# A change to a kernel

A Trainium2 kernel in raw Bass. Each change is traced through the code before it is run; then its result is given, and at the end why.

## The inputs

From the reference program:

~~~python
D_MODEL = 2048
BATCH = 1
SEQ = 512
DEPTH = 1
DEC_BATCH = 8
DEC_SEQ = 4
PAST_LEN = 1024
PAGE_SIZE = 128
N_HEADS = 8
N_KV_HEADS = 2
GQA = N_HEADS // N_KV_HEADS
HEAD_DIM = 128
ATTN_W = N_HEADS * HEAD_DIM
KV_W = N_KV_HEADS * HEAD_DIM
GATE_COLS = 3 * N_HEADS
BLOCK_CMP = 32
STRIDE_CMP = 16
CMP_HID = 256
SEL_BLOCK = 64
TOP_N = 16
WINDOW = 512
Q_BLOCK = 128
CONV_CH = D_MODEL - ATTN_W
CONV_W = 31
IN_COLS = ATTN_W + 6 * KV_W + GATE_COLS + 2 * CONV_CH
D_FF = 5632
FFN_CONV_W = 3
N_MEM = 256
MEM_HEADS = 4
MEM_HEAD_DIM = 128
MEM_W = MEM_HEADS * MEM_HEAD_DIM
ATTN_SCALE = HEAD_DIM ** -0.5
MEM_SCALE = MEM_HEAD_DIM ** -0.5
EPS = 1e-6
kernel_name = 'hymba_nsa_conformer_step'
~~~

The reference program's inputs, by name, type and shape:

~~~text
x_prompt: float32 [1, 512, 2048]
x_sample: float32 [8, 4, 2048]
cache_k_cmp: float32 [1, 80, 128, 2, 128]
cache_v_cmp: float32 [1, 80, 128, 2, 128]
cache_k_sel: float32 [1, 80, 128, 2, 128]
cache_v_sel: float32 [1, 80, 128, 2, 128]
cache_k_win: float32 [1, 8, 512, 2, 128]
cache_v_win: float32 [1, 8, 512, 2, 128]
state_conv: float32 [1, 8, 30, 1024]
state_ffn_conv: float32 [1, 8, 2, 5632]
cache_mem_k: float32 [1, 8, 256, 4, 128]
cache_mem_v: float32 [1, 8, 256, 4, 128]
page_table: int32 [8, 8]
mem_prompt: float32 [1, 256, 2048]
norm_mix_g: float32 [1, 2048]
w_in: float32 [1, 2048, 4632]
b_gate: float32 [1, 24]
cmp_k_pe: float32 [1, 32, 128]
cmp_k_w1: float32 [1, 4096, 256]
cmp_k_b1: float32 [1, 256]
cmp_k_w2: float32 [1, 256, 128]
cmp_v_pe: float32 [1, 32, 128]
cmp_v_w1: float32 [1, 4096, 256]
cmp_v_b1: float32 [1, 256]
cmp_v_w2: float32 [1, 256, 128]
conv_w: float32 [1, 31, 1024]
conv_b: float32 [1, 1024]
conv_ln_g: float32 [1, 1024]
conv_ln_b: float32 [1, 1024]
grp_norm_attn_g: float32 [1, 1024]
grp_norm_conv_g: float32 [1, 1024]
w_out: float32 [1, 2048, 2048]
norm_mem_g: float32 [1, 2048]
mem_norm_g: float32 [1, 2048]
w_mq: float32 [1, 2048, 512]
w_mk: float32 [1, 2048, 512]
w_mv: float32 [1, 2048, 512]
w_mo: float32 [1, 512, 2048]
norm_ffn_g: float32 [1, 2048]
w_ffn_gate: float32 [1, 2048, 5632]
w_ffn_up: float32 [1, 2048, 5632]
ffn_conv_w: float32 [1, 3, 5632]
ffn_conv_b: float32 [1, 5632]
w_ffn_down: float32 [1, 5632, 2048]
norm_final_g: float32 [2048]
~~~

## The kernel

This version passes the check below. Parts that the changes do not touch are left out, as marked.

~~~python
from contextlib import ExitStack
import numpy as np
import concourse.bass as bass
from concourse import mybir
F32 = mybir.dt.float32
I32 = mybir.dt.int32
ALU = mybir.AluOpType
ACT = mybir.ActivationFunctionType
AX_X = mybir.AxisListType.X
ds = bass.ds
P = 128
D = 2048
KT = D // P
SEQ = 512
NB, NT = 8, 4
SAMP = NB * NT
TOK = SEQ + SAMP
HALF = TOK // 2
QB = SEQ // P
HEADS, KV, GQA, DH = 8, 2, 4, 128
ATT = HEADS * DH
KVW = KV * DH
GATES = 3 * HEADS
CCH = D - ATT
CT = CCH // P
# ... lines 26 to 34 left out
BLK, STR, HID = 32, 16, 256
# ... lines 36 to 47 left out
T_Q, T_KC, T_VC, T_KS, T_VS, T_KW, T_VW = 0, 8, 10, 12, 14, 16, 18
N_QKV = 20
# ... lines 50 to 52 left out
PRODUCTS = 7
# ... lines 54 to 80 left out
    def __init__(self, eng, sem, base=0):
        self.eng, self.sem, self.n = eng, sem, base
# ... lines 83 to 90 left out
def hybrid_step(nc, A, O):
    _, CONST_AT, _ = constants()
    NCONST = max(b for _, b in CONST_AT.values())
    with ExitStack() as ctx:
        def sb(name, shape, dt=F32):
            return ctx.enter_context(nc.sbuf_tensor(name, shape, dt))
        def sem(name):
            return ctx.enter_context(nc.semaphore(name))
        XR = sb("xT_region_b", [P, 2 * KT * TOK + 32])
        XT = XR[:, 0:KT * TOK].rearrange("p (a b) -> p a b", a=KT)
        RB = XR[:, KT * TOK + 32:]
        SPILL = nc.dram_tensor("residual_spill", (P, KT * TOK), F32, kind="Internal").ap()
        RC = sb("region_c", [P, N_QKV * TOK])
        RF = sb("region_f", [P, KT * TOK])
        RING = sb("weight_ring", [P, 4, 2048])
        VT = sb("v_tok", [P, 5, 4, DH])
        CST = sb("consts", [P, NCONST])
        ONES = sb("ones", [P, P])
        CONVP = sb("convp", [P, CT, 35])
# ... lines 110 to 122 left out
        PS = ctx.enter_context(nc.psum_tensor("ps", [P, 8, 512], F32))
# ... lines 124 to 132 left out
        def flat(t, off, *shape, rows=P):
            n = int(np.prod(shape))
            v = t[0:rows, off:off + n]
            names = "abcd"[:len(shape)]
            if len(shape) == 1:
                return v
            return v.rearrange(f"p ({' '.join(names)}) -> p {' '.join(names)}", **dict(zip(names, shape)))
# ... lines 140 to 143 left out
        HTL = flat(RB, 0, KT, TOK)
        C = flat(RC, 0, N_QKV, TOK)
        MIX = flat(RF, 0, KT, TOK)
# ... lines 147 to 163 left out
        KX = [[(flat(XR, 0, STR - 1, 2, WIDE), 0, STR - 1), (flat(RF, 1536, 1, 2, WIDE), STR - 1, STR)],
              [(flat(XR, STR * 2 * WIDE, STR, 2, PAIRS), 0, STR)]]
        def kx_at(half, l):
            rows, l0, _ = KX[half][l >= STR - 1 and half == 0]
            return rows[:, l - l0]
        EXA = EX[:, :, :].rearrange("p a b -> p (a b)")
        SUMR = [EXA[:, HID * s:HID * (s + 1)] for s in range(3)]
# ... lines 171 to 178 left out
        VC = flat(RF, 0, 2 * SEG, DH)
        VCP = flat(RF, 2048, KV, DH)
        PGS = [flat(RF, 2304 + 1024 * s, 4, KVW) for s in range(2)]
# ... lines 182 to 187 left out
        s_gain = [sem("gained_by_act"), sem("gained_by_dve")]
        s_xsq = sem("first_squares_ready")
# ... lines 190 to 194 left out
        s_slab = [sem(f"slab_loaded{j}") for j in range(4)]
        s_used = [sem(f"slab_used{j}") for j in range(4)]
        s_ps = [sem(f"psum_pair_read{j}") for j in range(4)]
        s_tr = sem("transposed")
# ... lines 199 to 211 left out
        s_sg = sem("glu_sigmoid")
        s_u = sem("glu_gated")
        s_cv = sem("conv_tile_done")
        s_cvl = sem("conv_own")
        s_mu = sem("ln_centered")
# ... lines 217 to 222 stand in the diff
        jobs, total = {}, 0
        for name, n in (("x", 20), ("vec", 1), ("conv", 1), ("state", 4), ("cmpp", 1),
                        ("gate", 1), ("ucap", 4), ("gsmp", 1), ("kvtok", 10), ("pages", 12), ("kvlast", 5), ("cmp", 60), ("attn", 48),
                        ("s_cmp", 4), ("s_win", 2 * NB), ("s_sel", 4 * NB), ("s_p", 8), ("s_o", 4),
                        ("memr", 8), ("memk", 2), ("mp", 8), ("ms", 2 * NB), ("msp", 1),
# ... lines 228 to 230 left out
        def end_of(name):
            names = list(jobs)
            k = names.index(name)
            return jobs[names[k + 1]] if k + 1 < len(names) else total
        def turned(eng, upto):
            for p in range(2):
# ... lines 237 to 243 stand in the diff
            ffn_plan.append((f0, n, g, g + n))
            g += n + 8
            f0 += n
        FFN_PAIRS = g
        OUT_TICKS = 4 * OUT_PAIRS
        FFN_TICKS = OUT_TICKS + sum(7 * n + 32 for n in FFN_CHUNKS)
        NRM, c = {}, 0
        for k, (name, n) in enumerate((("mix", 0), ("lnmu", 8), ("lnvar", 8), ("gconv", 8), ("gattn", 8),
                                       ("mem", 0), ("ffn", 0))):
            NRM[name] = (k, c, n)
            c += n
        ROOTS = {n: k - (k > 1) for n, (k, _, _) in NRM.items()}
        HBASE, c = {}, 0
        for name, n in (("mix", 16), ("gconv", 8), ("gattn", 8), ("mem", 16), ("ffn", 16)):
# ... lines 258 to 266 left out
        for p_ in range(4):
            for l in range(STR):
                if l % 2 == 0 and p_ < 3:
                    PAGE_AT[8 * p_ + 8 + l // 2] = c
                    c += 2
                if l == 3 and p_:
                    W2_AT[p_ - 1] = c
# ... lines 274 to 279 stand in the diff
        def kv_stored(kk):
            return 16 * sum(kv_stores(j) for j in range(kk) if j % 3 == kk % 3)
        SQ = [EX[:, k, 0:TOK] for k in range(2)]
        def bank(k):
            return PS[:, 6 + k % 2, :]
        def x_bank(k):
            return PS[:, (k - jobs["x"]) % 8, :]
        def x_job(k):
            tt, m = divmod(k - jobs["x"], 4)
# ... lines 289 to 293 left out
        def conv_job(k):
            return [(CONVP[:, :, :].rearrange("p a b -> p (a b)"), bank(k)[:, 0:CT * 35])]
# ... lines 296 to 302 left out
        def kvtok_job(k):
            kk = k - jobs["kvtok"] if k < end_of("kvtok") else 10 + k - jobs["kvlast"]
            m, tt = divmod(kk, 5)
            n = P if tt < 4 else SAMP
            src = bank(k).rearrange("p (a d) -> p a d", a=4)
            out = [(KVR[kk % 3][0:n], src[0:n])]
            if m:
                out.append((VT[0:n, tt, 2 * m - 2:2 * m, :], src[0:n, 2:4]))
            return out
        def gsmp_job(k):
            return [(GSMP[:, :, :].rearrange("p k j -> p (k j)"), bank(k)[:, 0:6])]
# ... lines 314 to 320 stand in the diff
            return [(UR[which][0:n, m * 512:m * 512 + 512], bank(k)[0:n, :])]
        def page_job(step, kv):
            b, pg4 = divmod(step % 8, 2)
            at = (b * KV + kv) * (CHUNKS // 2) + pg4 * 16
            src = bank(PAGE_AT[step] + kv).rearrange("p (m e l) -> p l e m", e=2, l=STR)
            return [(rows[:, :, :, at:at + 16], src[:, l0:l1]) for rows, l0, l1 in KX[step // 8 % 2]]
        def w2_job(p_, n):
            kind, half = divmod(p_, 2)
# ... lines 329 to 336 left out
        PBUF = [flat(RB, 4352 * s, GQA, 1055) for s in range(2)] + [flat(XR, 0, GQA, 1055)]
# ... lines 338 to 344 left out
        def attn_pieces(u):
            kv, qb = UNITS[u]
            out = [(j * P, P, VT[:, j, 2 + kv, :]) for j in range(qb + 1)]
            out += [(512 + j * P, P, VT[:, j, kv, :]) for j in range(qb + 1)]
# ... lines 349 to 368 left out
        s_sp = sem("residual_spilled")
# ... lines 370 to 452 left out
        EXF = EX[:, :, :].rearrange("p a b -> p (a b)")
        X1, U2, U3, U4 = EXF[:, 40:312], EXF[:, 312:584], EXF[:, 860:1132], EXF[:, 1132:1404]
# ... lines 455 to 572 left out
        def _(sp):
# ... lines 574 to 582 left out
            def glu_slabs(i, first=0, end=4):
                for j in range(first, end):
                    if type(i) is not int:
                        sp.wait_ge(s_used[j], i + SGR["glu"])
                    col = i * 256 + (GLU + (j // 2) * P + (j % 2) * CCH)
                    sp.dma_start(RING[:, j, :].rearrange("p (t n) -> p t n", t=KT),
                                 w_tiles(w_in)[:, :, ds(col, P)]).then_inc(s_slab[j], 16)
# ... lines 590 to 606 left out
            sp.dma_start(SPILL, XR[:, 0:KT * TOK]).then_inc(s_sp, 16)
            with sp.Fori(1, 4) as i:
                glu_slabs(i)
            with sp.Fori(0, 5) as i:
                for j in range(4):
                    sp.wait_ge(s_used[j], i + SGR["qkv"])
                    sp.dma_start(RING[:, j, :].rearrange("p (t n) -> p t n", t=KT),
                                 w_tiles(w_in)[:, :, ds(i * 512 + j * P, P)]).then_inc(s_slab[j], 16)
            sp.wait_ge(s_ptb, 16)
            turned(sp, end_of("gsmp"))
            sp.wait_ge(s_cv, CT)
            sp.wait_ge(s_gm, 1)
            def w1_slab(kind, j):
                sp.wait_ge(s_used[j], SGR["w1k"] + kind)
                w1 = A[f"cmp_{'kv'[kind]}_w1"][0].rearrange("(l p) f -> p l f", p=P)
                sp.dma_start(RING[:, j, :].rearrange("p (l f) -> p l f", l=8), w1[:, 8 * j:8 * j + 8, :]).then_inc(s_slab[j], 16)
# ... lines 623 to 672 left out
            with sp.Fori(0, 3) as i:
                for k in range(2):
                    for j in range(2):
                        sp.wait_ge(s_prod, i * (2 * PRODUCTS) + (PRODUCTS * k + (4, 7)[j]))
                        load_out(k, j, ds(i * 512 + (512 + k * 256), 256))
            sp.wait_ge(s_prod, PRODUCTS * OUT_PAIRS)
            for k, n in enumerate(("w_mk", "w_mv")):
                for j in range(4):
                    sp.wait_ge(s_used[j], SGR["mk"] + k)
                    sp.dma_start(RING[:, j, :].rearrange("p (t n) -> p t n", t=4),
                                 w_tiles(A[n][0])[:, 4 * j:4 * j + 4, :]).then_inc(s_slab[j], 16)
            for j in range(4):
                sp.wait_ge(s_used[j], SGR["mq"])
                sp.dma_start(RING[:, j, :].rearrange("p (t n) -> p t n", t=KT),
                             w_tiles(A["w_mq"][0])[:, :, j * P:(j + 1) * P]).then_inc(s_slab[j], 16)
            for j in range(4):
                sp.wait_ge(s_used[j], SGR["mo"])
                sp.dma_start(RING[:, j, :].rearrange("p (t n) -> p t n", t=4),
                             w_tiles(A["w_mo"][0])[:, :, j * 512:(j + 1) * 512]).then_inc(s_slab[j], 16)
            for j in range(4):
                sp.wait_ge(s_used[j], SGR["mo"])
# ... lines 694 to 707 left out
            for f0, n, gu, gd in ffn_plan:
                def load_gate_up(i, f0=f0, gu=gu):
                    for k in range(2):
                        for j in range(2):
                            if type(i) is int:
                                if k == 0 and j == 0:
                                    for r in range(4):
                                        sp.wait_ge(s_used[r], SGR["ffn"])
                            else:
                                sp.wait_ge(s_prod, i * (2 * PRODUCTS) + (PRODUCTS * (gu + k - 2) + (4, 7)[j]))
# ... lines 718 to 721 left out
                with sp.Fori(0, 4) as i:
                    for k in range(2):
                        for j in range(2):
                            sp.wait_ge(s_prod, i * (2 * PRODUCTS) + (PRODUCTS * (gd + k - 2) + (4, 7)[j]))
# ... lines 726 to 734 left out
        def _(pe):
# ... lines 736 to 746 left out
            def groups(n, sg, pg, kts, width, rhs):
                def group(i):
                    for j in range(4):
                        pe.wait_ge(s_slab[j], i * 16 + 16 * (sg + 1))
                        if type(i) is not int:
                            pe.wait_ge(s_ps[j], i + pg)
                        w = RING[:, j, 0:kts * P].rearrange("p (t n) -> p t n", t=kts)
                        tile(j, kts, lambda kt: w[:, kt, :], rhs).then_inc(s_used[j], 1)
                steps(pe, n, group, peel=pg == 0)
            def norm_sum(name, src=None, at=0):
                _, base, n = NRM[name]
# ... lines 758 to 772 left out
            def strassen(i, q, k, lo, hi, sums, ready, ws, clear=None):
                m = lo.shape[1]
                again = type(i) is not int or q >= 2
                def quad(n):
                    pe.wait_ge(s_quad, i * (2 * PRODUCTS) + (PRODUCTS * (q - 1) + n))
# ... lines 778 to 854 left out
            def gate_products():
                pe.wait_ge(s_wg, 48)
                pe.wait_ge(s_ps[1], 1)
# ... lines 858 to 862 left out
            def first_group():
                for j in range(4):
                    pe.wait_ge(s_slab[j], 16)
# ... lines 866 to 870 left out
                    for kt in range(KT):
                        if j == 0:
                            pe.wait_ge(s_gain[kt % 2], kt // 2 + 1)
                        if j == 2:
                            pe.wait_ge(s_h, kt + 1)
                        for h in range(2):
                            mm = pe.matmul(PS[:, 2 * j + h, 0:HALF], w[:, kt, :], HTL[:, kt, h * HALF:(h + 1) * HALF],
# ... lines 878 to 880 left out
                    mm.then_inc(s_used[j], 1)
                    if j == 0:
# ... lines 883 to 885 left out
                        for h in range(2):
                            mm = pe.matmul(PS[:, 4 + h, 0:HALF], ONES[:, :], SG[:, h * HALF:(h + 1) * HALF], start=True, stop=True)
                        mm.then_inc(s_xss, 1)
                gate_products()
            def glu_group(i):
                for j in range(4):
                    pe.wait_ge(s_slab[j], i * 16 + 16)
                    pe.wait_ge(s_ps[j], i)
                    if j == 1:
                        pe.wait_ge(s_gs, 1)
                    w = RING[:, j, 0:KT * P].rearrange("p (t n) -> p t n", t=KT)
                    tile(j, KT, lambda kt: w[:, kt, :], hrhs(HTL)).then_inc(s_used[j], 1)
# ... lines 898 to 908 left out
            def beside_qkv(g):
                if g == 0:
                    k = jobs["gate"]
                    tr_bank(k)
                    for tt in range(5):
                        n = P if tt < 4 else SAMP
# ... lines 915 to 921 stand in the diff
                            tr_bank(k)
                            for a in range(4):
                                src = UC[:, 4 * m + a, 0:PREV] if which == 0 else UC[:, 4 * m + a, PREV:PREV + SAMP]
                                n = PREV if which == 0 else SAMP
                                ins = turn(bank(k)[0:n, a * P:(a + 1) * P], src)
                            ins.then_inc(s_tr, 1)
                    turned(pe, end_of("gate"))
                    k = jobs["gsmp"]
                    tr_bank(k)
                    for r in range(GQA):
                        gsrc = GTOK[0:SAMP, 4, :].rearrange("p (k g j) -> p k g j", k=KV, g=GQA)[:, :, r, :]
# ... lines 933 to 939 stand in the diff
                if g >= 3:
                    for tt in range(5):
                        n = P if tt < 4 else SAMP
                        m = g - 3
                        k = kv_at(5 * m + tt)
                        tr_bank(k)
                        for a in range(4):
                            ins = turn(bank(k)[0:n, a * P:(a + 1) * P], C[:, T_KC + 4 * m + a, tt * P:tt * P + n])
                        ins.then_inc(s_tr, 1)
                if g == 3:
                    turned(pe, jobs["kvtok"] + 5)
                    norm_sum("gconv", at=6)
            def bank_clear(g):
                if g == 0:
                    turned(pe, end_of("gate"))
                if g == 1:
                    pe.wait_ge(s_mu, 1)
                if g == 2 or g == 3:
# ... lines 958 to 973 stand in the diff
                        page_turn(2 * j + 1)
            pe.wait_ge(s_ps[3], PGR["out"])
            beside_qkv(5)
            def second_layer(p_):
                kind, half = divmod(p_, 2)
# ... lines 979 to 999 left out
            for j in range(3):
                pe.wait_ge(s_ps[j], PGR["out"])
# ... lines 1002 to 1004 left out
            w1 = RING[:, :, :].rearrange("p a (l f) -> p (a l) f", l=8)
            for p_ in range(4):
                kind, half = divmod(p_, 2)
                later = NEXT if half else NEXTW
                for l in range(STR):
                    g = p_ * STR + l
                    for j in (l // 8, 2 + l // 8):
                        pe.wait_ge(s_slab[j], 16 * (SGR["w1k"] + kind + 1))
                    pe.wait_ge(s_fir, g + 1)
                    first, last = l == 0, l == STR - 1
                    for f in range(HT):
                        c = slice(f * P, (f + 1) * P)
                        for r in ((0, 1, 2), (2, 1, 0))[f]:
                            if p_ and first:
                                pe.wait_ge(*((s_my, 2 * p_ - 1 + f), (s_yy, 4 * p_ - 3 + 2 * f), (s_yy, 4 * p_ - 2 + 2 * f))[r])
                            lhs = (SUMR[g % 3][:, c], w1[:, l, c], w1[:, STR + l, c])[r]
                            rhs = (kx_at(half, l)[:, 1, :], kx_at(half, l)[:, 0, :], DIFR[g % 3][:, 0:later])[r]
                            mm = pe.matmul(PS[:, 3 * f + r, 0:rhs.shape[1]], lhs, rhs, start=first, stop=last)
                            if f and r and half and l % 8 == 7:
                                mm.then_inc(s_used[l // 8 + 2 * (r - 1)], 1)
# ... lines 1025 to 1030 left out
            def scores(u):
# ... lines 1032 to 1040 left out
                for h in range(GQA):
# ... lines 1042 to 1046 left out
                    pe.matmul(PS[:, 2 * (s % 2) + 1, 0:n], q, C[:, T_KS + kv, 0:n], start=True, stop=True).then_inc(s_sc, 1)
# ... lines 1048 to 1076 left out
            for kv in range(KV):
# ... lines 1078 to 1081 left out
                pe.matmul(PS[:, kv, 96:128], QA[:, kv, :], C[:, T_KW + kv, SEQ:TOK], start=True, stop=True).then_inc(s_s1, 1)
# ... lines 1083 to 1172 left out
            pe.wait_ge(s_quad, PRODUCTS * OUT_PAIRS)
# ... lines 1174 to 1182 left out
            for kind in range(2):
                for j in range(4):
                    pe.wait_ge(s_slab[j], 16 * (SGR["mk"] + kind + 1))
# ... lines 1186 to 1191 left out
                    mm.then_inc(s_used[j], 1)
# ... lines 1193 to 1204 left out
            pe.wait_ge(s_h, HBASE["ffn"])
            turned(pe, end_of("memk"))
            pe.wait_ge(s_mke, 2)
            groups(1, SGR["mq"], PGR["mq"], KT, P, hrhs(HTL))
            for j in range(4):
                pe.wait_ge(s_ps[j], PGR["mo"])
# ... lines 1211 to 1275 left out
            for m in range(4):
                pe.wait_ge(s_slab[m], 16 * (SGR["mo"] + 1))
                w = RING[:, m, :].rearrange("p (t n) -> p t n", t=4)
                for j in range(4):
                    pe.wait_ge(s_ps[j], PGR["mo"] + m)
                    tile(j, MH, lambda kt: w[:, kt, j * P:(j + 1) * P], hrhs(QM)).then_inc(s_used[m] if j == 3 else s_mop, 1)
            pe.wait_ge(s_ps[0], PGR["ffn"])
# ... lines 1283 to 1289 left out
            pe.wait_ge(s_ps[3], PGR["ffn"])
# ... lines 1291 to 1297 left out
            for j in range(1, 3):
                pe.wait_ge(s_ps[j], PGR["ffn"])
            h_ready = [(s_h, HBASE["ffn"] + 8), (s_h, HBASE["ffn"] + 16), (s_tsum, 2), (s_tsum, 3), (s_tsum, 1), (s_tsum, 4)]
            for f0, n, gu, gd in ffn_plan:
# ... lines 1302 to 1313 left out
                for i in range(4):
# ... lines 1315 to 1317 left out
                    pe.wait_ge(s_quad, PRODUCTS * (gd + 2 * i + 1))
# ... lines 1319 to 1321 left out
                    first, end, _ = late_turned(i)
# ... lines 1323 to 1333 left out
            pe.wait_ge(s_quad, PRODUCTS * FFN_PAIRS)
# ... lines 1335 to 1345 left out
        def _(act):
# ... lines 1347 to 1352 left out
            def turned_tiles(name, job):
                for k in range(jobs[name], end_of(name)):
                    turned_tile(k, job)
            def first_product(i, q, k):
                act.wait_ge(s_prod, i * (2 * PRODUCTS) + (PRODUCTS * q + 1))
                if type(i) is not int or q:
                    act.wait_ge(s_quad, i * (2 * PRODUCTS) + (PRODUCTS * (q - 1) + 2))
                act.activation(X1, prod(k, 0), ACT.Copy).then_inc(s_part, 1)
            def squares(name, src, ready, pair=0):
                _, base, n = NRM[name]
                for kt in range(n):
                    ready(kt)
                    if base + kt >= 2:
                        act.wait_ge(s_ss, base + kt - 1)
                    act.activation(SQ[(base + kt) % 2], src(kt), ACT.Square).then_inc(s_sq, 1)
                act.wait_ge(s_ss, base + n)
                if ROOTS[name]:
                    act.wait_ge(s_rs, ROOTS[name])
                act.activation(halves(SG[:, :]), PAIR[pair], ACT.Sqrt, bias=cst("eps"), scale=1.0 / (n * P)).then_inc(s_rt, 1)
# ... lines 1372 to 1379 left out
            def late_root(which, pair):
                act.wait_ge(s_nss, which + 1)
                act.activation(halves(SG[:, :]), PAIR[pair], ACT.Sqrt, bias=cst("eps"), scale=1.0 / D).then_inc(s_rt, 1)
            turned_tiles("x", x_job)
            turned_tiles("vec", vec_job)
            act.wait_ge(s_tr, end_of("vec"))
            turned(act, end_of("vec"))
            for kt in range(0, KT, 2):
                act.activation(HTL[:, kt, :], XT[:, kt, :], ACT.Copy, scale=VEC[:, kt, 0:1]).then_inc(s_gain[0], 1)
            for kt in range(KT):
                if kt >= 3:
                    act.wait_ge(s_xad, kt - 2)
                act.activation(SQ[kt % 2] if kt else SG[:, :], XT[:, kt, :], ACT.Square).then_inc(s_xsq, 1)
            turned_tiles("conv", conv_job)
            turned_tiles("state", state_job)
            turned_tiles("cmpp", cmpp_job)
            act.wait_ge(s_const, 16)
            act.wait_ge(s_xss, 1)
            act.activation(halves(SG[:, :]), PAIR[2], ACT.Sqrt, bias=cst("eps"), scale=1.0 / D).then_inc(s_rt, 1)
            act.wait_ge(s_g0, 1)
            act.activation(SG[:, :], SG[:, :], ACT.Sigmoid).then_inc(s_sg, 1)
            act.wait_ge(s_used[3], 1)
            act.wait_ge(s_u, 1)
# ... lines 1403 to 1405 left out
            act.activation(halves(GT), PS[0:GATES, 2:4, 0:HALF], ACT.Sigmoid, bias=BG[:, :]).then_inc(s_gs, 1)
            def glu_gate(i):
                for t in range(2):
                    act.wait_ge(s_used[2 * t + 1], i + 1)
                    act.wait_ge(s_u, i * 2 + t)
# ... lines 1411 to 1413 left out
            def turned_rows(m):
                for kk in range(5 * m, 5 * m + 5):
                    k = kv_at(kk)
                    if k % 2 == 0 and kk >= 3:
                        act.wait_ge(s_kst[kk % 3], kv_stored(kk))
                    turned_tile(k, kvtok_job)
            def pages_turned(step):
# ... lines 1421 to 1453 stand in the diff
                    for r in range(3):
                        act.wait_ge(s_kst[r], kv_stored(15 + r))
                for n in range(W2N[p_]):
                    turned_tile(W2_AT[p_] + n, lambda k: w2_job(p_, n))
            act.wait_ge(s_h, HBASE["gattn"])
            for step in (6, 7):
                pages_turned(step)
            for p_ in range(4):
                kind, half = divmod(p_, 2)
# ... lines 1463 to 1469 left out
                for f in range(HT):
                    act.activation(HOD[f][:, 0:width], PS[:, 3 * f, 0:width], ACT.Copy).then_inc(s_my, 1)
                if p_:
                    act.wait_ge(s_tr, W2_AT[p_ - 1] + W2N[p_ - 1])
                for f in range(HT):
# ... lines 1475 to 1477 left out
                    for dst, segs, n, at in ((HIDS, SEG, CHUNKS // 2, 0), (HIDP, KV, SEQ // STR // 2, 1)):
                        if dst is HIDP and half:
                            continue
                        out = dst[:, f, :].rearrange("p (s n) -> p s n", s=segs)
                        src = HEV[f][:, at * PAIRS:at * PAIRS + segs * n].rearrange("p (s n) -> p s n", s=segs)
                        act.activation(out[:, :, 0:2 * n - 1:2], src, ACT.Gelu_apprx_tanh, bias=BIAS[:, f:f + 1])
                        src = HOD[f][:, at * PAIRS:at * PAIRS + segs * n].rearrange("p (s n) -> p s n", s=segs)
                        ins = act.activation(out[:, :, 1:2 * n - 1:2], src[:, :, 0:n - 1], ACT.Gelu_apprx_tanh, bias=BIAS[:, f:f + 1])
                ins.then_inc(s_ge, 1)
            outputs(3)
            for u in range(10):
                if u >= 2:
# ... lines 1490 to 1496 left out
                    act.activation(C[:, kv * GQA:(kv + 1) * GQA, qb * P:(qb + 1) * P],
                                   PS[:, 5, :].rearrange("p (g q) -> p g q", g=GQA), ACT.Copy).then_inc(s_ov, 1)
# ... lines 1499 to 1559 left out
            act.activation(MRT, MSQ, ACT.Sqrt, bias=cst("eps"), scale=1.0 / D).then_inc(s_mrt, 1)
# ... lines 1561 to 1572 left out
            for kind, dst in ((0, KMT), (1, VMT)):
                act.wait_ge(s_used[3], SGR["mk"] + kind + 1)
                act.activation(dst, PS[:, 2 * kind:2 * kind + 2, :], ACT.Copy).then_inc(s_mke, 1)
# ... lines 1576 to 1578 left out
            for j in range(4):
                act.wait_ge(s_used[j], SGR["mq"] + 1)
                act.activation(halves(QM[:, j, :]), PAIR[j], ACT.Copy).then_inc(s_ps[j], 1)
            for u in range(QB + 1):
# ... lines 1583 to 1590 left out
                if u:
# ... lines 1592 to 1596 left out
                    act.activation(QM[:, :, (u - 1) * P:u * P], PS[:, 4 + (u - 1) % 2, :].rearrange("p (h q) -> p h q", h=MH),
                                   ACT.Copy).then_inc(s_mov, 1)
# ... lines 1599 to 1604 left out
            act.activation(PMS, PS[:, 0, 0:NMEM], ACT.Exp, bias=MNM[:, 0, 0:1], scale=SCALE, accum_out=MSU[:, 0, 0:1]).then_inc(s_mex, 1)
            turned_tiles("msp", mem_job)
            act.wait_ge(s_mpv, QB + NB)
            act.activation(QM[:, :, SEQ:TOK], PS[:, 2, 0:P].rearrange("p (h r) -> p h r", h=MH), ACT.Copy).then_inc(s_mov, 1)
            late_squares(1, lambda kt: act.wait_ge(s_ps[kt % 4], PGR["mo"] + kt // 4 + 1))
            late_root(1, 0)
            turned_tiles("ffp", ffp_job)
            for f0, n, gu, gd in ffn_plan:
                def gate_up(i, f0=f0, gu=gu):
                    first_product(i, gu, 0)
                    first_product(i, gu + 1, 1)
                    act.wait_ge(s_quad, i * (2 * PRODUCTS) + PRODUCTS * (gu + 1))
# ... lines 1617 to 1621 left out
                    for t in range(2):
                        act.wait_ge(s_fc, i * 2 + (f0 + t + 1))
                        act.activation(FC[t], FC[t], ACT.Silu).then_inc(s_fs, 1)
# ... lines 1625 to 1637 left out
                for i in range(4):
                    first_product(0, gd + 2 * i, 0)
                    for t in range(4 * i - 4, 4 * i) if i else ():
                        final_square(t)
                        act.wait_ge(s_fsq, t + 1)
                        act.activation(XT[:, t, :], XT[:, t, :], ACT.Copy, scale=VEC[:, t, 4:5]).then_inc(s_fg, 1)
# ... lines 1644 to 1650 left out
            act.activation(FRT[0:SAMP, 4:5], PS[0:SAMP, 5, 4:5], ACT.Sqrt, bias=cst("eps", SAMP), scale=1.0 / D).then_inc(s_frt, 1)
            act.activation(FRT[:, 0:4], PS[:, 5, 0:4], ACT.Sqrt, bias=cst("eps"), scale=1.0 / D).then_inc(s_frt, 1)
            act.wait_ge(s_frs, 2)
            turned(act, end_of("y"))
            for tt in range(5):
                n = P if tt < 4 else SAMP
                act.activation(YR[tt][0:n, 0:1024], YR[tt][0:n, 0:1024], ACT.Copy, scale=FRS[0:n, tt:tt + 1]).then_inc(s_ya, 1)
        @block.vector
        def _(dve):
# ... lines 1660 to 1666 left out
            def turned_tiles(name, job):
                for k in range(jobs[name], end_of(name)):
                    turned_tile(k, job)
# ... lines 1670 to 1678 left out
            def weight_sums(i, q, k, m, ws):
                w = ffn_w(k, m)
                a11, a12, a21, a22 = w[:, 0, :, 0, :], w[:, 1, :, 0, :], w[:, 0, :, 1, :], w[:, 1, :, 1, :]
# ... lines 1682 to 1685 left out
                if begun:
                    dve.wait_ge(s_prod, i * (2 * PRODUCTS) + (PRODUCTS * (q - 1) + 5))
                dve.tensor_tensor(s1, a21, a22, ALU.add).then_inc(s_wsum, 1)
                dve.wait_ge(s_wsum, i * 8 + (4 * q + 1))
                dve.tensor_tensor(s2, s1, a11, ALU.subtract).then_inc(s_wsum, 1)
                dve.tensor_tensor(a21, a11, a21, ALU.subtract).then_inc(s_wsum, 1)
                dve.wait_ge(s_wsum, i * 8 + (4 * q + 2))
                if begun:
                    dve.wait_ge(s_prod, i * (2 * PRODUCTS) + (PRODUCTS * (q - 1) + 6))
                dve.tensor_tensor(s4, a12, s2, ALU.subtract).then_inc(s_wsum, 1)
            def done(i, q, r):
                dve.wait_ge(s_prod, i * (2 * PRODUCTS) + (PRODUCTS * q + r + 1))
            def sums(i, q, r):
                dve.wait_ge(s_quad, i * (2 * PRODUCTS) + (PRODUCTS * q + r))
            def middle(i, q, k):
                done(i, q, 2)
                dve.tensor_tensor(U2, prod(k, 2), X1, ALU.add).then_inc(s_quad, 1)
                done(i, q, 3)
                sums(i, q, 2)
                dve.tensor_tensor(U3, prod(k, 3), U2, ALU.add).then_inc(s_quad, 1)
                done(i, q, 4)
                dve.tensor_tensor(U4, prod(k, 4), U2, ALU.add).then_inc(s_quad, 1)
# ... lines 1708 to 1734 left out
            for kt in range(1, KT, 2):
                dve.tensor_scalar(HTL[:, kt, :], XT[:, kt, :], VEC[:, kt, 0:1], None, ALU.mult).then_inc(s_gain[1], 1)
            for kt in range(1, KT):
                dve.wait_ge(s_xsq, kt + 1)
# ... lines 1739 to 1749 left out
            dve.wait_ge(s_gain[0], KT // 2)
            dve.wait_ge(s_gain[1], KT // 2)
            for kt in range(KT):
                if kt < KT - 1:
                    dve.wait_ge(s_raw, kt + 1)
                else:
                    dve.wait_ge(s_used[1], 1)
                dve.tensor_tensor(HTL[:, kt, :], HTL[:, kt, :], RS[:, :], ALU.mult).then_inc(s_h, 1)
            dve.wait_ge(s_h, KT)
            STEPS = 2 * (2 + 3 + 2 + (CW - 1) + 1 + 1)
            def conv_tiles(i):
                loop = Chain(dve, s_cvl, i * STEPS)
                for t in range(2):
                    ct = i * 2 + t
                    taps, E, S = CWT[:, t, :], ext_p[t], ext_s[t]
                    loop.tick(dve.tensor_copy(CWT[:, ds(t, 1), :], CONVP[:, ds(ct, 1), :]))
                    loop.tick(dve.tensor_copy(S[:, :, 0:PREV], STT[:, ds(ct, 1), :].rearrange("p o (b t) -> p (o b) t", b=NB)))
                    dve.wait_ge(s_used[2 * t], i + 1)
                    first, second = PAIR[2 * t][:, 0, :], PAIR[2 * t][:, 1, :]
                    if type(i) is int and t == 0:
                        dve.wait_ge(s_used[1], 1)
# ... lines 1771 to 1773 left out
                    loop.tick(dve.tensor_tensor(E[:, PREV:PREV + HALF], first, SG[:, 0:HALF], ALU.mult))
                    loop.tick(dve.tensor_tensor(E[:, PREV + HALF:PREV + SEQ], second[:, 0:SEQ - HALF], SG[:, HALF:SEQ], ALU.mult))
                    loop.step(dve.tensor_tensor(S[:, :, PREV:PREV + NT], second[:, SEQ - HALF:HALF].rearrange("p (b t) -> p b t", b=NB),
                                                SG[:, SEQ:TOK].rearrange("p (b t) -> p b t", b=NB), ALU.mult))
                    dve.tensor_copy(UC[:, ds(ct, 1), 0:PREV].rearrange("p o t -> p (o t)"), E[:, SEQ:SEQ + PREV]).then_inc(s_ps[2 * t], 1)
                    dve.tensor_copy(UC[:, ds(ct, 1), PREV:].rearrange("p o (b t) -> p (o b) t", b=NB), S[:, :, PREV:]).then_inc(s_ps[2 * t + 1], 1)
# ... lines 1780 to 1782 left out
                    dve.tensor_tensor(PROD, win, tb, ALU.mult).then_inc(s_u, 1)
                    loop.tick(dve.tensor_scalar(RS[:, 0:SEQ], E[:, 0:SEQ], taps[:, 0:1], taps[:, CW:CW + 1], ALU.mult, ALU.add))
                    dve.wait_ge(s_u, ct + 1)
# ... lines 1786 to 1791 left out
                    loop.tick(dve.tensor_copy(MIX[:, ds(ct + CT, 1), 0:HALF].rearrange("p o t -> p (o t)"), RS[:, 0:HALF]))
                    dve.tensor_copy(MIX[:, ds(ct + CT, 1), HALF:].rearrange("p o t -> p (o t)"), RS[:, HALF:TOK]).then_inc(s_cv, 1)
            conv_tiles(0)
            with dve.Fori(1, 4) as i:
                conv_tiles(i)
            def turned_rows(m):
                for kk in range(5 * m, 5 * m + 5):
                    k = kv_at(kk)
                    if k % 2 == 1 and kk >= 3:
# ... lines 1801 to 1821 stand in the diff
            def prompt_rows(kind):
                for kv in range(KV):
                    at = PAIRS + kv * 16
                    src = C[:, T_KC + 2 * kind + kv, 0:SEQ].rearrange("p (m e l) -> p l e m", e=2, l=STR)
                    for rows, l0, l1 in KX[0]:
                        own.tick(dve.tensor_copy(rows[:, :, :, at:at + 16], src[:, l0:l1]))
# ... lines 1828 to 1831 left out
            turned_rows(1)
            dve.wait_ge(s_gain[0], KT // 2)
            dve.wait_ge(s_xsq, KT)
            dve.wait_ge(s_sp, 16)
# ... lines 1836 to 1838 left out
            turned_rows(2)
# ... lines 1840 to 1845 left out
            w1 = RING[:, :, :].rearrange("p a (l f) -> p (a l) f", l=8)
            def operands(p_, l):
                kind, half = divmod(p_, 2)
# ... lines 1849 to 1852 left out
                for j in (l // 8, 2 + l // 8):
                    dve.wait_ge(s_slab[j], 16 * (SGR["w1k"] + kind + 1))
# ... lines 1855 to 1863 left out
                dve.tensor_tensor(kx[:, 0, :], kx[:, 0, :], kx[:, 1, :], ALU.subtract).then_inc(s_fir, 1)
# ... lines 1865 to 2058 left out
            b11, b12, b21, b22 = [MIX[:, 8 - 8 * j:16 - 8 * j, h * HALF:(h + 1) * HALF] for j in range(2) for h in range(2)]
            dve.wait_ge(s_h, HBASE["gattn"])
            dve.tensor_tensor(OTS[0], b12, b11, ALU.subtract).then_inc(s_osum, 1)
# ... lines 2062 to 2065 left out
            dve.tensor_tensor(OTS[1], b22, OTS[0], ALU.subtract).then_inc(s_osum, 1)
            dve.tensor_tensor(b12, b22, b12, ALU.subtract).then_inc(s_osum, 1)
            dve.wait_ge(s_osum, 2)
            dve.tensor_tensor(OTS[2], b21, OTS[1], ALU.subtract).then_inc(s_osum, 1)
# ... lines 2070 to 2131 left out
            for m in range(4):
                for j in range(4):
                    if j < 3:
                        dve.wait_ge(s_mop, 3 * m + j + 1)
                    else:
                        dve.wait_ge(s_used[m], SGR["mo"] + 1)
                    dve.tensor_tensor(halves(XT[:, 4 * m + j, :]), PAIR[j], halves(XT[:, 4 * m + j, :]), ALU.add).then_inc(s_ps[j], 1)
# ... lines 2139 to 2150 left out
            b11, b12, b21, b22 = [HTL[:, 8 * j:8 * j + 8, h * HALF:(h + 1) * HALF] for j in range(2) for h in range(2)]
            ffn_normed(0, 8)
            dve.wait_ge(s_h, HBASE["ffn"] + 8)
            dve.tensor_tensor(HTS[0], b12, b11, ALU.subtract).then_inc(s_tsum, 1)
            ffn_normed(8, 16)
            dve.wait_ge(s_h, HBASE["ffn"] + 16)
            dve.wait_ge(s_tsum, 1)
            dve.tensor_tensor(HTS[1], b22, HTS[0], ALU.subtract).then_inc(s_tsum, 1)
            dve.tensor_tensor(b12, b22, b12, ALU.subtract).then_inc(s_tsum, 1)
            dve.wait_ge(s_tsum, 2)
            dve.tensor_tensor(HTS[2], b21, HTS[1], ALU.subtract).then_inc(s_tsum, 1)
# ... lines 2162 to 2169 left out
            for f0, n, gu, gd in ffn_plan:
                def gate_up(i, f0=f0, gu=gu, ticks=ticks):
# ... lines 2172 to 2203 left out
                    lo, hi = slice(0, HALF), slice(HALF, TOK)
# ... lines 2205 to 2265 left out
        def _(pool):
# ... lines 2267 to 2319 left out
def kernel(**inputs):
# ... lines 2321 to 2323 left out
    consts, _, gate_rows = constants()
# ... lines 2325 to 2334 left out
~~~

## The check

Each version is built for the chip and then run in the instruction-level simulator with its race detector on. The run must end, and the outputs must be finite and agree with the reference within bounds. A version can fail by a data race, a semaphore race, a deadlock, NaN or inf, wrong values, a read of memory that it has not written, or a refusal by the build. The simulator fills memory that was never written with NaN and refuses most reads of bytes that still belong to an earlier tile.

## Change 1, to the kernel above

~~~diff
--- before.py
+++ after.py
@@ -217,6 +217,11 @@
         s_yl = sem("ln_scaled")
         s_y = sem("conv_silu")
         s_ust = sem("conv_state_stored")
+        s_qsum = sem("input_token_sums")
+        s_qws = sem("input_weight_sums")
+        s_qp = sem("input_products")
+        s_qx = sem("input_first_copied")
+        s_qq = sem("input_products_read")
         s_spread = sem("gates_spread")
         s_out = sem("stored")
         s_pool = sem("pool_own")
@@ -237,7 +242,7 @@
                 if (upto + 1 - p) // 2:
                     eng.wait_ge(s_te[p], (upto + 1 - p) // 2)
         SGR = {"glu": 0, "qkv": 4, "w1k": 9, "w1v": 10, "mk": 11, "mv": 12, "mq": 13, "mo": 14, "ffn": 15}
-        PGR = {"glu": 0, "qkv": 4, "out": 9, "mq": 9, "mo": 10, "ffn": 14}
+        PGR = {"glu": 0, "qkv": 4, "out": 6, "mq": 6, "mo": 7, "ffn": 11}
         OUT_PAIRS = KT // 2
         ffn_plan, g, f0 = [], OUT_PAIRS, 0
         for n in FFN_CHUNKS:
@@ -274,6 +279,13 @@
                     c += W2N[p_ - 1]
         W2_AT[3] = c
         assert c + W2N[3] == end_of("cmp")
+        QTS = [flat(XR, 2176 * s, 8, HALF) for s in range(4)]
+        QWS = [flat(RC, T_KW * TOK, 1024), flat(RC, T_KW * TOK + 1024, 1024), flat(VT[:, :, :, :].rearrange("p a b c -> p (a b c)"), 0, 1024)]
+        QX = flat(RF, 1536, HALF)
+        QU = [flat(RF, 2416 + HALF * s, HALF) for s in range(3)]
+        QREAD = (0, 1, 2, 3, 5, 6, 7)
+        def q_bank(q, r):
+            return PS[:, (PRODUCTS * q + r) % 6, 0:HALF]
         def kv_stores(kk):
             m, tt = divmod(kk, 5)
             return 2 * NB if m == 2 and tt == 4 else 2
@@ -314,7 +326,7 @@
         def gate_job(k):
             return [(GTOK[:, 0:4, :], bank(k)[:, 0:96].rearrange("p (a g) -> p a g", a=4)),
                     (GTOK[0:SAMP, 4, :], bank(k)[0:SAMP, 96:120])]
-        UR = [flat(RC, T_KW * TOK, CCH), flat(RC, T_VW * TOK, CCH)]
+        UR = [flat(RF, 0, CCH), flat(VT[:, :, :, :].rearrange("p a b c -> p (a b c)"), 1536, CCH)]
         def ucap_job(k):
             which, m = divmod(k - jobs["ucap"], 2)
             n = PREV if which == 0 else SAMP
@@ -915,7 +927,7 @@
                         ins = turn(bank(k)[0:n, tt * GATES:(tt + 1) * GATES], GT[:, tt * P:tt * P + n])
                     ins.then_inc(s_tr, 1)
                 if g == 1:
-                    pe.wait_ge(s_u, CT)
+                    pe.wait_ge(s_cv, CT)
                     for which in range(2):
                         for m in range(2):
                             k = jobs["ucap"] + 2 * which + m
@@ -933,7 +945,6 @@
                         mm = pe.matmul(bank(k)[:, 0:6].rearrange("p (k j) -> p k j", k=KV), SELG[:, r, :], gsrc, start=(r == 0), stop=(r == GQA - 1))
                     mm.then_inc(s_tr, 1)
                     turned(pe, end_of("gsmp"))
-                    pe.wait_ge(s_cv, CT)
                     norm_sum("lnmu", lambda kt: MIX[:, CT + kt, :], at=6)
                 if g == 2:
                     norm_sum("lnvar", at=6)
@@ -958,16 +969,66 @@
                     pe.wait_ge(s_rt, g)
                 if g == 4:
                     turned(pe, end_of("pages"))
+            def input_product(q, r, lhs, rhs, slabs=()):
+                n = PRODUCTS * q + r
+                if n < 6:
+                    pe.wait_ge(s_ps[n // 2], PGR["qkv"] + 1)
+                else:
+                    q0, r0 = divmod(n - 6, PRODUCTS)
+                    if r0:
+                        pe.wait_ge(s_qq, PRODUCTS * q0 + QREAD[r0])
+                    else:
+                        pe.wait_ge(s_qx, q0 + 1)
+                for t in range(8):
+                    mm = pe.matmul(q_bank(q, r), lhs[:, t * P:(t + 1) * P], rhs[:, t, :], start=(t == 0), stop=(t == 7))
+                    if t < len(slabs):
+                        mm.then_inc(s_used[slabs[t]], 1)
+                mm.then_inc(s_qp, 1)
+            lo, hi = HTL[:, 0:8, :], HTL[:, 8:16, :]
+            def input_pair(g, q, k):
+                top, bottom = RING[:, 2 * k, :], RING[:, 2 * k + 1, :]
+                pe.wait_ge(s_slab[2 * k], 16 * (SGR["qkv"] + g + 1))
+                input_product(q, 0, top[:, 0:1024], lo[:, :, 0:HALF])
+                input_product(q, 1, top[:, 1024:2048], hi[:, :, 0:HALF])
+                if k:
+                    bank_clear(g)
+                pe.wait_ge(s_qsum, 2)
+                pe.wait_ge(s_qws, 4 * q + 2)
+                input_product(q, 2, QWS[1], QTS[1])
+                pe.wait_ge(s_slab[2 * k + 1], 16 * (SGR["qkv"] + g + 1))
+                pe.wait_ge(s_qsum, 3)
+                pe.wait_ge(s_qws, 4 * q + 3)
+                input_product(q, 3, bottom[:, 0:1024], QTS[3])
+                if k == 0:
+                    if g == 1:
+                        pe.wait_ge(s_ps[3], PGR["qkv"] + 1)
+                    else:
+                        pe.wait_ge(s_qq, PRODUCTS * 2 * (g - 1))
+                    beside_qkv(g)
+                input_product(q, 4, QWS[0], QTS[0])
+                pe.wait_ge(s_qsum, 4)
+                input_product(q, 5, bottom[:, 1024:2048], QTS[2])
+                pe.wait_ge(s_qws, 4 * q + 4)
+                input_product(q, 6, QWS[2], hi[:, :, HALF:TOK], slabs=(2 * k, 2 * k + 1))
             for g in range(5):
+                if 1 <= g <= 3:
+                    for k in range(2):
+                        input_pair(g, 2 * (g - 1) + k, k)
+                    continue
                 for j in range(4):
                     pe.wait_ge(s_slab[j], 16 * (SGR["qkv"] + g + 1))
-                    pe.wait_ge(s_ps[j], PGR["qkv"] + g)
+                    if g:
+                        pe.wait_ge(s_qx, 6)
+                        pe.wait_ge(s_qq, PRODUCTS * 6)
+                    else:
+                        pe.wait_ge(s_ps[j], PGR["qkv"])
                     if j == 3:
                         bank_clear(g)
                     w = RING[:, j, 0:KT * P].rearrange("p (t n) -> p t n", t=KT)
                     tile(j, KT, lambda kt: w[:, kt, :], hrhs(HTL)).then_inc(s_used[j], 1)
                     if j == 0:
-                        pe.wait_ge(s_ps[3], PGR["qkv"] + g)
+                        if g == 0:
+                            pe.wait_ge(s_ps[3], PGR["qkv"])
                         beside_qkv(g)
                     if g == 4 and j < 3:
                         page_turn(2 * j)
@@ -1421,33 +1482,42 @@
                 for kv in range(KV):
                     turned_tile(PAGE_AT[step] + kv, lambda k: page_job(step, kv))
             for g in range(5):
+                if 1 <= g <= 3:
+                    for k in range(2):
+                        q = 2 * (g - 1) + k
+                        if q:
+                            act.wait_ge(s_qq, PRODUCTS * (q - 1) + 2)
+                        else:
+                            act.wait_ge(s_cv, CT)
+                        act.wait_ge(s_qp, PRODUCTS * q + 1)
+                        act.activation(QX, q_bank(q, 0), ACT.Copy).then_inc(s_qx, 1)
+                        if g == 1 and k == 0:
+                            turned_tiles("ucap", ucap_job)
+                            turned_tiles("gsmp", gsmp_job)
+                        if g == 2 and k == 0:
+                            squares("lnvar", lambda kt: MIX[:, CT + kt, :], lambda kt: act.wait_ge(s_mu, kt + 1), pair=3)
+                        if g == 2 and k == 1:
+                            for kt in range(CT):
+                                act.wait_ge(s_yl, kt + 1)
+                                act.activation(MIX[:, CT + kt, :], MIX[:, CT + kt, :], ACT.Silu, bias=CONVP[:, kt, 33:34]).then_inc(s_y, 1)
+                        if g == 3 and k == 0:
+                            act.wait_ge(s_ust, 16 * (1 + NB))
+                            turned_rows(0)
+                            squares("gconv", lambda kt: MIX[:, CT + kt, :], lambda kt: act.wait_ge(s_y, kt + 1), pair=3)
+                    continue
                 for j in range(4):
                     act.wait_ge(s_used[j], SGR["qkv"] + 1 + g)
-                    if g == 4 and j == 0:
-                        act.wait_ge(s_ust, 16 * (1 + NB))
                     act.activation(halves(C[:, 4 * g + j, :]), PAIR[j], ACT.Copy).then_inc(s_ps[j], 1)
                     if j == 0:
                         if g == 0:
                             turned_tiles("gate", gate_job)
-                        if g == 1:
-                            turned_tiles("ucap", ucap_job)
-                            turned_tiles("gsmp", gsmp_job)
-                        if g == 2:
-                            squares("lnvar", lambda kt: MIX[:, CT + kt, :], lambda kt: act.wait_ge(s_mu, kt + 1), pair=3)
-                        if g >= 3:
-                            turned_rows(g - 3)
-                        if g == 3:
-                            squares("gconv", lambda kt: MIX[:, CT + kt, :], lambda kt: act.wait_ge(s_y, kt + 1), pair=3)
-                    if g == 4 and j < 3:
-                        if j == 0:
+                        else:
+                            turned_rows(1)
                             act.wait_ge(s_gain[1], KT // 2)
                             act.wait_ge(s_sp, 16)
+                    if g == 4 and j < 3:
                         pages_turned(2 * j)
                         pages_turned(2 * j + 1)
-                    if g == 2 and j == 2:
-                        for kt in range(CT):
-                            act.wait_ge(s_yl, kt + 1)
-                            act.activation(MIX[:, CT + kt, :], MIX[:, CT + kt, :], ACT.Silu, bias=CONVP[:, kt, 33:34]).then_inc(s_y, 1)
             turned_rows(2)
             def outputs(p_):
                 if p_ == 2:
@@ -1801,21 +1871,99 @@
                         dve.wait_ge(s_kst[kk % 3], kv_stored(kk))
                     turned_tile(k, kvtok_job)
             turned_tiles("gate", gate_job)
+            dve.wait_ge(s_tr, end_of("gate"))
+            b11, b12, b21, b22 = [HTL[:, 8 * j:8 * j + 8, h * HALF:(h + 1) * HALF] for j in range(2) for h in range(2)]
+            dve.wait_ge(s_gain[0], KT // 2)
+            dve.wait_ge(s_xsq, KT)
+            dve.wait_ge(s_sp, 16)
+            dve.tensor_tensor(QTS[0], b12, b11, ALU.subtract).then_inc(s_qsum, 1)
+            dve.wait_ge(s_qsum, 1)
+            dve.tensor_tensor(QTS[1], b22, QTS[0], ALU.subtract).then_inc(s_qsum, 1)
+            def input_weight_sums(q):
+                g, k = q // 2 + 1, q % 2
+                top, bottom = RING[:, 2 * k, :], RING[:, 2 * k + 1, :]
+                a11, a12, a21, a22 = top[:, 0:1024], top[:, 1024:2048], bottom[:, 0:1024], bottom[:, 1024:2048]
+                for j in range(2):
+                    dve.wait_ge(s_slab[2 * k + j], 16 * (SGR["qkv"] + g + 1))
+                if q:
+                    dve.wait_ge(s_qp, PRODUCTS * (q - 1) + 5)
+                dve.tensor_tensor(QWS[0], a21, a22, ALU.add).then_inc(s_qws, 1)
+                dve.wait_ge(s_qws, 4 * q + 1)
+                dve.tensor_tensor(QWS[1], QWS[0], a11, ALU.subtract).then_inc(s_qws, 1)
+                dve.tensor_tensor(a21, a11, a21, ALU.subtract).then_inc(s_qws, 1)
+                dve.wait_ge(s_qws, 4 * q + 2)
+                if q:
+                    dve.wait_ge(s_qp, PRODUCTS * (q - 1) + 7)
+                dve.tensor_tensor(QWS[2], a12, QWS[1], ALU.subtract).then_inc(s_qws, 1)
+            def input_tiles(q):
+                return [C[:, 4 + 2 * q + a, h * HALF:(h + 1) * HALF] for a in range(2) for h in range(2)]
+            def input_first(q):
+                dve.wait_ge(s_qp, PRODUCTS * q + 2)
+                dve.wait_ge(s_qx, q + 1)
+                dve.tensor_tensor(input_tiles(q)[0], q_bank(q, 1), QX, ALU.add).then_inc(s_qq, 1)
+            def input_middle(q):
+                U2, U3, _ = QU
+                dve.wait_ge(s_qp, PRODUCTS * q + 3)
+                dve.tensor_tensor(U2, q_bank(q, 2), QX, ALU.add).then_inc(s_qq, 1)
+                dve.wait_ge(s_qp, PRODUCTS * q + 4)
+                dve.wait_ge(s_qq, PRODUCTS * q + 2)
+                dve.tensor_tensor(U3, q_bank(q, 3), U2, ALU.add).then_inc(s_qq, 1)
+            def input_last(q):
+                c11, c12, c21, c22 = input_tiles(q)
+                U2, U3, U4 = QU
+                dve.wait_ge(s_qp, PRODUCTS * q + 5)
+                dve.tensor_tensor(U4, q_bank(q, 4), U2, ALU.add).then_inc(s_qq, 1)
+                dve.wait_ge(s_qq, PRODUCTS * q + 3)
+                dve.tensor_tensor(c22, q_bank(q, 4), U3, ALU.add).then_inc(s_qq, 1)
+                dve.wait_ge(s_qp, PRODUCTS * q + 6)
+                dve.tensor_tensor(c21, q_bank(q, 5), U3, ALU.add).then_inc(s_qq, 1)
+                dve.wait_ge(s_qp, PRODUCTS * q + 7)
+                dve.wait_ge(s_qq, PRODUCTS * q + 4)
+                dve.tensor_tensor(c12, q_bank(q, 6), U4, ALU.add).then_inc(s_qq, 1)
+            input_weight_sums(0)
+            dve.wait_ge(s_qsum, 2)
+            dve.tensor_tensor(QTS[3], b22, b12, ALU.subtract).then_inc(s_qsum, 1)
+            dve.tensor_tensor(QTS[2], b21, QTS[1], ALU.subtract).then_inc(s_qsum, 1)
+            input_first(0)
+            input_middle(0)
             turned_tiles("ucap", ucap_job)
             turned_tiles("gsmp", gsmp_job)
+            input_last(0)
+            input_weight_sums(1)
             dve.wait_ge(s_ss, NRM["lnmu"][1] + CT)
             own.step(dve.tensor_scalar(halves(RS[:, :]), PAIR[3], 1.0 / CCH, None, ALU.mult))
             for kt in range(CT):
                 dve.tensor_tensor(MIX[:, CT + kt, :], MIX[:, CT + kt, :], RS[:, :], ALU.subtract).then_inc(s_mu, 1)
+            input_first(1)
+            input_middle(1)
+            input_last(1)
+            input_weight_sums(2)
+            input_first(2)
+            input_middle(2)
+            input_last(2)
+            input_weight_sums(3)
             dve.wait_ge(s_mu, CT)
             inverse_root()
+            input_first(3)
             for kt in range(CT):
                 dve.scalar_tensor_tensor(out=MIX[:, CT + kt, :], in0=MIX[:, CT + kt, :], scalar=CONVP[:, kt, 32:33], in1=RS[:, :],
                                          op0=ALU.mult, op1=ALU.mult).then_inc(s_yl, 1)
+            input_middle(3)
+            input_last(3)
+            input_weight_sums(4)
+            input_first(4)
+            input_middle(4)
+            dve.wait_ge(s_ust, 16 * (1 + NB))
+            turned_rows(0)
+            input_last(4)
+            input_weight_sums(5)
             dve.wait_ge(s_yl, CT)
-            turned_rows(0)
             inverse_root()
+            input_first(5)
             normed(CT, lambda kt: MIX[:, CT + kt, :], lambda kt: MIX[:, CT + kt, :], lambda kt: CONVP[:, kt, 34:35])
+            input_middle(5)
+            input_last(5)
+            dve.wait_ge(s_qq, PRODUCTS * 6)
             def pages_turned(step):
                 for kv in range(KV):
                     turned_tile(PAGE_AT[step] + kv, lambda k: page_job(step, kv))
~~~

### Trace

1. Hunks in order.
- New semaphores s_qsum, s_qws, s_qp, s_qx, s_qq.
- PGR "out"/"mq"/"mo"/"ffn" drop by 3.
- New views: QTS in XR 0..8704, QWS in RC tiles 16..19 and VT 0..1024, QX in RF 1536..1808, QU in RF 2416..3232, and `q_bank` over banks 0..5.
- UR moves to RF 0..1024 and VT 1536..2560.
- `beside_qkv(1)` waits s_cv instead of s_u.
- PE groups 1..3 become six seven-product pairs.
- ACT copies product 0. The conv activations and turned_rows(0) move.
- DVE gains the weight sums, token sums and combinations.
- Neither the sp nor the pool block is touched.

2. Is the algebra right? Slab 2k holds a11 (kt 0..7) and a12 (kt 8..15); slab 2k+1 holds a21 and a22.
- QWS[0]=a21+a22, QWS[1]=that-a11, a21:=a11-a21, QWS[2]=a12-QWS[1].
- QTS[0]=b12-b11, QTS[1]=b22-QTS[0], QTS[3]=b22-b12, QTS[2]=b21-QTS[1].
- Products are a11·b11, a12·b21, S2·T2, S3·T3, S1·T1, a22·(b21-T2), S4·b22.
- c11=P0+P1, U2=P0+P2, U3=U2+P3, U4=U2+P4, c22=P4+U3, c21=P5+U3, c12=P6+U4.

This is Winograd's form with the sign folded into QTS[2]. Tiles `4 + 2*q + a` give 4,5 for q=0, 8,9 for q=2 and 14,15 for q=5, so groups 1..3 are covered.

3. Are PSUM banks reused too early? Product n uses bank n%6.
- n=0..5 wait `s_ps[n // 2]` >= 5, which is group 0 evacuated.
- n=6 waits s_qx 1. n=7 waits s_qq 1. n=10 is the reuse of (0,4) and waits s_qq 5, after both U4 and c22.
- n=41 reuses (5,0) and waits s_qx 6.

Transposes and norms stay in banks 6 and 7. Group 4 waits s_qx 6 and s_qq 42. The products share no bank with the transposes and norms.

4. Weight buffers.
- QWS[0] is rewritten after s_qp 7(q-1)+5, its last reader. QWS[2] is rewritten after 7(q-1)+7.
- QWS[1] was read by product 2, which is earlier in PE order, and MATMULs complete in program order.
- s_used for both slabs rises on the first two matmuls of product 6. By then products 0..5 are complete, and s_qws 4q+4 covers the DVE reads, so the ring refill is ordered.

5. s_ps counts: glu gives 4, g=0 gives 5, g=4 gives 6. That agrees with "out": 6 and with the three missing evacuations.

6. Deadlock by hand.
- q=0: PE issues P0..P3 while DVE does first and middle. beside_qkv(1) turns ucap and gsmp, and ACT and DVE reach both after the QX copy and input_middle(0). lnmu's sum follows, then P4..P6.
- q=1: P2 waits `s_mu` 1. DVE gets there after input_last(0) and weight_sums(1), both fed by finished products.
- q=2: beside_qkv(2) waits s_qq 14, after input_last(1). ACT's lnvar squares run after its copy.
- q=3: bank_clear(2) waits s_rt 2, already on its way. DVE does first(3), then the s_yl scaling, which lets ACT's Silu loop finish before copy 4.
- q=4: beside_qkv(3) waits s_qq 28. DVE then does turned_rows(0) before input_last(4), and PE issues P4 only after beside_qkv(3). These agree.
- q=5: s_rt 3 comes from the gconv squares before copy 5.

No cycle appears in the printed lines. The issuer of the s_ust stores is left out.

7. XR: QTS overwrites XT. DVE waits `s_gain[0]` 8, `s_xsq` 16 and `s_sp` 16, so ACT's reads and the spill have landed. Later KX writes by ACT follow s_used 9, and those by DVE follow s_qq 42. Both come after all products.

8. VT: QWS[2] ends at 1024 and UR[1] starts at 1536. turned_rows(1) writes VT after s_ust and after group 4 starts. RC tiles 16..19 are written by ACT only after s_used 9. Both are ordered.

9. QX: ACT's copy q waits s_qq 7(q-1)+2, meaning c11 and U2 have been read; copy 0 waits s_cv. The RAW chains on U2, U3 and U4 wait s_qq +2, +3 and +4, which is needed because the Trainium skill says DVE's DRAIN does not make a same-engine read-after-write safe. All are present.

10. QU lies in RF 2416..3232. Who else owns those bytes? `PGS = [flat(RF, 2304 + 1024 * s, 4, KVW) ...]` makes PGS[0] RF 2304..3328, which contains all of QU. PGS is filled by page DMAs, and PE's page_turn(0) in group 4 reads it. What holds the first load back?
- The sp stream runs the qkv loop. Its last trip waits `s_used[j]` >= 8, reached by the early matmuls of product (5,6).
- Next come `s_ptb` 16, gsmp turned, `s_cv` CT and `s_gm` 1, all old events by q=5.
- Waits on the page table and on conv are what an engine needs before loading pages over conv scratch in RF. The w1 slabs need neither.

The load statement itself is in lines 623 to 672, left out.

11. When does DVE finish with QU? `tensor_tensor(c12, q_bank(q, 6), U4, ALU.add)` for q=5 waits s_qp 42, the eighth matmul of product (5,6). s_used[3] rises on the second. U4 at 2960..3232 is therefore still to be read, and possibly U3 too, when sp is released. No sp line waits s_qq, and none can have been added, since the diff leaves that block alone. Could an older unseen wait cover it? s_used >= 9 would, as PE's group 4 waits s_qq 42. Page 0, however, is needed right after the tile of j=0 in group 4, so a prefetch gated that late would be unusual. This stays open toward a race: DMA write of PGS[0] against DVE reads of QU.

12. UR[0] in RF 0..1024 is written after PE's s_cv wait, through s_tr, so conv scratch is finished. The s_ust wait now stands before turned_rows(0), which protects whatever row buffers lie there.

13. Weighing: algebra, banks, ring, counters and token sums close. The weakest access is QU inside PGS[0], with an untouched page-loading stream whose printed waits can all be satisfied before input_last(5) has finished. The forecast is a data race on RF between the first page load and DVE's last combinations. The uncertainty is the left-out load line.

Verdict before the run: it fails with a data race (chance of passing: 40 in 100).

### Result

The version failed with a data race.

~~~text
RaceCondition: Single-core race (core 0)
WRITE(region_f) without proper synchronization with prior op READ(region_f) which is DVE instruction #502, but this WRITE is only synchronized with DVE instructions through #489. The current op is SDMA packets on HWDGE queue of SP (qSPDynamicHW) engines 0,1,2,3,4,5,6,7,8,9,10,11,12,13,14,15 (#67 on engine 0).
Prior Instruction I-14208 : DVE TensorTensor wait:S[input_products]>=40 out=[dt.float32@region_f_set+2960:[[8704, 128], [1, 272]]] in=[dt.float32@ps_set+1536:[[4096, 128], [1, 272]], dt.float32@region_f_set+2416:[[8704, 128], [1, 272]]] op=AluOpType.add  update:S[input_products_read]++1
Current Instruction I-173 :  SP DMACopy out=[dt.float32@region_f_set+2304:[[8704, 128], [1, 256]], R64[SP_bcreg0_lo:SP_bcreg0_hi]] in=[dt.float32@in_cache_k_cmp_set:R[SP_tmp_171][[256, 128], [1, 256]], R64[SP_bcreg0_lo:SP_bcreg0_hi]] queue=qSPDynamicHW mode=Copy oob_is_err=True cce_op=AluOpType.bypass single_packet=False ant_dge_precooked=True  update:S[pages_loaded0]+=16
~~~

## Trying a fix

Steps 10 and 11 found it. DVE #502, waiting `input_products` >= 40, is U4 of q=5; it reads U2 at 2416, inside the page DMA's 2304..2560. SP is ordered only through DVE #489. SP must wait for all 42 `s_qq` counts before loading pages.

~~~diff
--- before.py
+++ after.py
@@ -629,4 +629,5 @@
             sp.wait_ge(s_cv, CT)
             sp.wait_ge(s_gm, 1)
+            sp.wait_ge(s_qq, PRODUCTS * 6)
             def w1_slab(kind, j):
                 sp.wait_ge(s_used[j], SGR["w1k"] + kind)
~~~

`s_qq` reaches 42 on the last c12, after every read of QU, so SP's page loads follow them. A deadlock is unlikely: SP has already passed `s_used` 8, raised in product (5,6), which follows `turned_rows(0)` and all the slab loads that DVE's remaining steps need. Group 4 waits for the same count. The main risk is a second race, hidden so far, where QX, UR or VT meets a left-out access. Chance of passing: 77 in 100.

The patched version passed the check.

The pass confirms that SP's wait on `s_qq` cures the race. It gives up the overlap of page loads with DVE's last combinations. Two phrases go too far. "must wait for all 42": disjoint scratch would also serve. While QU stays there the full count is the safe one: U2's last read brings count 39, but U3's brings 41 and U4's 42, and `PGS[0]` covers all three. "raised in product (5,6)" is true of slabs 2 and 3; slabs 0 and 1 reach 8 in (4,6). That the page loads stand after the new wait rests on left-out lines, and the pass bears it out. The patched version was not run on a chip.

## Why change 1 failed

The deciding rule, from the message and the Trainium skill's overview page, is that engines run in parallel and are ordered only through semaphores. A count that frees a weight slab says nothing about DVE's later reads of scratch.

Before the change these lines needed no such wait: ACT copied each projection from PSUM straight into C, and no DVE combination kept operands in RF. A chip could be harmed: the DMA may overwrite U2 before U4 reads it, giving wrong projections (not run).

The trace in hindsight. The forecast was right, by the right cause. Steps 10 and 11 decided it.

Step 10 errs in "reached by the early matmuls of product (5,6)": that holds for slabs 2 and 3, while slabs 0 and 1 reach 8 in product (4,6). Step 11 names U4 "and possibly U3 too" but misses U2, the reported operand, which is just as exposed. Step 9 errs in "c11 and U2 have been read": that count means both have been formed, so QX has been read, while U3 and U4 read U2 later.

Step 10's reading of what the SP waits are for, and step 11's remark on a late-gated prefetch, were guesses about left-out lines. The result settles that doubt: no unseen wait covers the load. The doubt about the unseen `s_ust` issuer did not show up in the patched version.

To carry over. When scratch is placed in a region that a DMA stream later fills, compare the byte ranges. Then check that the waits before the fill together imply the last access to the overlapping scratch, not merely the matmul that frees a weight slab.
